# A change to a kernel

A Trainium2 kernel in Tile. Each change is traced through the code before it is run; then its result is given, and at the end why.

## The inputs

From the reference program:

~~~python
D_MODEL = 1024
BATCH = 1
SEQ = 1024
DEPTH = 1
NSA_HEADS = 8
NSA_KV_HEADS = 2
NSA_HEAD_DIM = 64
NSA_GROUP = NSA_HEADS // NSA_KV_HEADS
NSA_WIDTH = NSA_HEADS * NSA_HEAD_DIM
NSA_KV_WIDTH = NSA_KV_HEADS * NSA_HEAD_DIM
CMP_BLOCK = 32
CMP_STRIDE = 16
CMP_HIDDEN = 256
SEL_BLOCK = 64
N_SELECT = 8
WINDOW = 512
QUERY_BLOCK = 64
GDN_HEADS = 4
GDN_HEAD_DIM = 128
GDN_WIDTH = GDN_HEADS * GDN_HEAD_DIM
GDN_CONV = 4
GDN_CHUNK = 64
MIX_WIDTH = NSA_WIDTH + GDN_WIDTH
D_FF = 2816
FFN_CONV = 3
EPS = 1e-6
SPLIT_SIZES = (NSA_WIDTH, 6 * NSA_KV_WIDTH, 3 * NSA_HEADS, 3 * GDN_WIDTH, GDN_WIDTH, GDN_HEADS, GDN_HEADS)
IN_WIDTH = sum(SPLIT_SIZES)
SPLIT_POINTS = tuple(int(v) for v in np.cumsum(SPLIT_SIZES)[:-1])
kernel_name = "hymba_nsa_gdn_convffn"
_drawn_inputs = setup_inputs
def setup_inputs(seed: int = 0) -> dict:
    key = jax.random.key(seed)
    ks = jax.random.split(key, 24)
    L = DEPTH
    f32 = jnp.float32
    nrm = lambda k, shape, scale: jax.random.normal(k, shape, f32) * scale
    dt = jnp.exp(jax.random.uniform(ks[13], (L, GDN_HEADS), f32, np.log(1e-3), np.log(1e-1)))
    return {
        "x": nrm(ks[0], (BATCH, SEQ, D_MODEL), 1.0),
        "norm_mix": 1.0 + nrm(ks[1], (L, D_MODEL), 0.02),
        "w_in": nrm(ks[2], (L, D_MODEL, IN_WIDTH), D_MODEL ** -0.5),
        "cmp_pos_k": nrm(ks[3], (L, CMP_BLOCK, NSA_HEAD_DIM), 0.1),
        "cmp_pos_v": nrm(ks[4], (L, CMP_BLOCK, NSA_HEAD_DIM), 0.1),
        "cmp_k_w1": nrm(ks[5], (L, CMP_BLOCK * NSA_HEAD_DIM, CMP_HIDDEN), (CMP_BLOCK * NSA_HEAD_DIM) ** -0.5),
        "cmp_k_b1": nrm(ks[6], (L, CMP_HIDDEN), 0.01),
        "cmp_k_w2": nrm(ks[7], (L, CMP_HIDDEN, NSA_HEAD_DIM), CMP_HIDDEN ** -0.5),
        "cmp_v_w1": nrm(ks[8], (L, CMP_BLOCK * NSA_HEAD_DIM, CMP_HIDDEN), (CMP_BLOCK * NSA_HEAD_DIM) ** -0.5),
        "cmp_v_b1": nrm(ks[9], (L, CMP_HIDDEN), 0.01),
        "cmp_v_w2": nrm(ks[10], (L, CMP_HIDDEN, NSA_HEAD_DIM), CMP_HIDDEN ** -0.5),
        "nsa_norm": 1.0 + nrm(ks[11], (L, NSA_WIDTH), 0.02),
        "gdn_conv": nrm(ks[12], (L, GDN_CONV, 3 * GDN_WIDTH), GDN_CONV ** -0.5),
        "gdn_a_log": jnp.log(jax.random.uniform(ks[14], (L, GDN_HEADS), f32, 1.0, 16.0)),
        "gdn_dt_bias": dt + jnp.log(-jnp.expm1(-dt)),
        "gdn_norm": 1.0 + nrm(ks[15], (L, GDN_HEAD_DIM), 0.02),
        "w_out": nrm(ks[16], (L, MIX_WIDTH, D_MODEL), MIX_WIDTH ** -0.5),
        "norm_ffn": 1.0 + nrm(ks[17], (L, D_MODEL), 0.02),
        "ffn_up": nrm(ks[18], (L, D_MODEL, 2 * D_FF), D_MODEL ** -0.5),
        "ffn_conv": nrm(ks[19], (L, FFN_CONV, 2 * D_FF), FFN_CONV ** -0.5),
        "ffn_down": nrm(ks[20], (L, D_FF, D_MODEL), D_FF ** -0.5),
        "norm_final": 1.0 + nrm(ks[21], (D_MODEL,), 0.02),
    }
def setup_inputs(seed=0):
    import zlib
    import numpy as np
    out = dict(_drawn_inputs(seed))
    spreads = {}
    factors = {'cmp_pos_k': 2.844,
     'cmp_k_b1': 8.0,
     'cmp_v_b1': 5.808,
     'nsa_norm': 4.494,
     'gdn_norm': 8.0,
     'norm_ffn': 4.633,
     'norm_final': 2.748}
    for name, (base, spread) in spreads.items():
        noise = np.random.default_rng([zlib.crc32(name.encode()), seed]).standard_normal(out[name].shape)
        drawn = base * np.exp(spread * noise) if base else spread * noise
        out[name] = jnp.asarray(drawn.astype(out[name].dtype))
    for name, factor in factors.items():
        out[name] = (out[name] * factor).astype(out[name].dtype)
    return out
~~~

## The kernel

This version passes the check below. Parts that the changes do not touch are left out, as marked.

~~~python
from contextlib import ExitStack
import numpy as np
import concourse.bass as bass
import concourse.tile as tile
from concourse import mybir
from concourse._compat import with_exitstack
F32 = mybir.dt.float32
F32R = mybir.dt.float32r
AF = mybir.ActivationFunctionType
ALU = mybir.AluOpType
AX = mybir.AxisListType
PSUM = bass.MemoryType.PSUM
DRAM = bass.MemoryType.DRAM
P = 128
SEQ = 1024
NT = SEQ // P
DM = 1024
NK = DM // P
D_FF = 2816
NFF = D_FF // P
EPS = 1e-6
NEG = -1.0e30
V_NMIX, V_NNSA, V_NGDN, V_NFFN = 0, 8, 12, 13
V_GCONV = 21
V_FCONV = V_GCONV + 12 * 4
V_B1 = V_FCONV + 44 * 3
V_POS = V_B1 + 4
V_END = V_POS + 32
C_ID, C_U, C_CO, C_C0, C_C1, C_GM, C_DM, C_ZI = 0, 128, 256, 384, 512, 640, 704, 768
C_WM = 1024
C_CM = C_WM + 640
C_RV = C_CM + NT * 64
C_SK = C_RV + 1
C_SA = C_SK + 4 * 16
C_END = C_SA + 4 * 16
def shape_constants():
# ... lines 37 to 53 left out
    n = np.arange(64)
    for t in range(NT):
        q = t * P + i
        c[:, C_CM + t * 64:C_CM + (t + 1) * 64] = np.where(16 * n[None, :] + 31 <= q[:, None], 0.0, NEG)
    c[:, C_RV] = i >= 31
    j = np.arange(16)[None, :]
    for t in range(4, NT):
        cur = (2 * t + i // 64)[:, None]
        forced = (j == 0) | (j == cur) | (j == cur - 1)
# ... lines 63 to 66 left out
ORDER = (7, 6, 5, 4, 3, 2, 1, 0)
EARLY = 4
HALVES = ((1, (7, 6, 5, 4)), (0, (3, 2, 1, 0)))
class Ctx:
    pass
def interleave(gens, part=None):
    live = [[0, n, g] for g, n in gens]
    while live:
        e = min(live, key=lambda e: (e[0] + 0.5) / e[1])
        e[0] += 1
        if next(e[2], live) is live or (e[2] is part and e[0] >= e[1]):
            live.remove(e)
def bc(ap, axis, n):
    ap = ap.unsqueeze(axis)
    shape = list(ap.shape)
    shape[axis] = n
    return ap.broadcast_to(shape)
def split_weight(K, src, n=1024, low=None, pool=None, tags=("wh", "wl"), bufs=None, wr=None):
    nc = K.nc
    raw = (wr or K.wr).tile([P, n], F32, name="w_raw", tag="raw")
    nc.sync.dma_start(raw, src)
    pool, bufs = pool or K.wp, bufs or 2
    wh = pool.tile([P, n], F32R, name="w_h", tag=tags[0], bufs=bufs)
    nc.scalar.activation(wh, raw, AF.Copy)
    wl = pool.tile([P, n], F32R, name="w_l", tag=tags[1], bufs=bufs)
    (low or nc.gpsimd).tensor_tensor(out=wl, in0=raw, in1=wh.bitcast(F32), op=ALU.subtract)
    return wh, wl
def mm3(nc, out, terms):
    n = len(terms)
    for i, (ah, al, bh, bl) in enumerate(terms):
        nc.tensor.matmul(out, ah, bh, start=(i == 0), stop=False)
        nc.tensor.matmul(out, ah, bl, start=False, stop=False)
        nc.tensor.matmul(out, al, bh, start=False, stop=(i == n - 1))
def rsqrt_col(K, out, in_, n, scale, bias):
    nc = K.nc
    nc.vector.tensor_scalar(out=out, in0=in_, scalar1=scale, scalar2=bias, op0=ALU.mult, op1=ALU.add)
    nc.gpsimd.tensor_tensor(out=out, in0=out, in1=K.mhalf[:, 0:n], op=ALU.pow)
def norm_transpose(K, tiles, get_tile, put, pool, psum, tag, banks, xtile=None):
# ... lines 105 to 107 left out
    def transpose(k, j):
        if k not in ps:
            ps[k] = psum.tile([P, 512], F32, name="nt_ps", tag=tag)
        nc.tensor.transpose(ps[k][:, j * P:(j + 1) * P], xs[j][:, k * P:(k + 1) * P], K.ident)
    for i in tiles:
        j = i % 4
        xt = get_tile(i)
        xn = xtile(j) if xtile else pool.tile([P, DM], F32, name="nt_xn", tag="nt_xn", bufs=5)
        norm_tile(K, xt, xn, pool)
        xs[j] = xn
        for k in range(min(NK, banks)):
            transpose(k, j)
    for k in range(NK):
# ... lines 121 to 124 left out
def norm_tile(K, xt, xn, pool):
    nc = K.nc
    ss = pool.tile([P, 1], F32, name="nt_ss", tag="ss", bufs=4)
    nc.scalar.activation(xn, xt, AF.Square, accum_out=ss)
    rs = pool.tile([P, 1], F32, name="nt_rs", tag="rs", bufs=4)
    rsqrt_col(K, rs, ss, 1, 1.0 / DM, EPS)
    nc.vector.tensor_scalar(out=xn, in0=xt, scalar1=rs, scalar2=None, op0=ALU.mult)
def norm_one(K, xt, pool, psum, put):
    xn = pool.tile([P, DM], F32, name="nt_xn", tag="nt_xn", bufs=5)
    norm_tile(K, xt, xn, pool)
    for k0 in range(0, NK, 4):
        ps = psum.tile([P, 4, P], F32, name="nt_ps", tag="px")
        for k in range(4):
            K.nc.tensor.transpose(ps[:, k, :], xn[:, (k0 + k) * P:(k0 + k + 1) * P], K.ident)
        for k in range(4):
            put(k0 + k, ps[:, k, :])
def put_parts(K, h, l, ps, g):
    K.nc.scalar.activation(h, ps, AF.Copy, scale=g)
    K.nc.vector.scalar_tensor_tensor(out=l, in0=ps, scalar=g, in1=h.bitcast(F32), op0=ALU.mult, op1=ALU.subtract)
def proj_block(K, w, b):
    wh, wl = w
    ps = K.pp.tile([P, 512], F32, name="proj_ps", tag="proj")
    d = slice(b * 512, (b + 1) * 512)
    mm3(K.nc, ps, [(wh[:, k * P:(k + 1) * P], wl[:, k * P:(k + 1) * P], K.hH[:, k, d], K.hL[:, k, d])
                   for k in range(NK)])
    return ps
def gdn_gates(K, b):
# ... lines 152 to 154 left out
    t = lambda n, shape=(P, 4, 4): tp.tile(list(shape), F32, name=n, tag=n)
# ... lines 156 to 184 left out
    ps = K.pg.tile([P, 4, 16], F32, name="g_ps", tag="ga", bufs=1)
# ... lines 186 to 190 left out
    pt = K.pg.tile([16, P], F32, name="g_pt", tag="ga", bufs=1)
# ... lines 192 to 195 left out
def transposed(K, src):
    ps = K.pg.tile([P, 4, P], F32, name="tr_ps", tag="ga", bufs=1)
    for h in range(4):
        K.nc.tensor.transpose(ps[:, h, :], src[:, h, :], K.ident)
    return ps
def junk(K):
    return K.gt.tile([P, P], F32, name="junk", tag="junk")
def gdn_pre(K, p):
    nc = K.nc
    sts = []
    ug = K.gt.tile([P, 8, 64], F32, name="ug", tag="ug", bufs=1)
    nc.gpsimd.tensor_tensor(out=ug, in0=bc(K.gmask, 1, 8), in1=bc(K.g[:, 8 * p:8 * p + 8], 2, 64), op=ALU.mult)
    dps = K.pg.tile([P, 8, 64], F32, name="nd_ps", tag="ga", bufs=1)
    nc.tensor.matmul(dps, K.cst[:, C_CO - P:C_CO], ug, start=True, stop=True)
    nc.scalar.activation(ug, dps, AF.Exp)
    for t in (2 * p, 2 * p + 1):
        st = Ctx()
        sts.append(st)
        kq = K.gl.tile([P, 2, 4, P], F32, name="kq", tag="kq", bufs=4)
        nc.sync.dma_start(kq, K.d_kqv[:, 0:2, :, t * P:(t + 1) * P])
        sm = K.gs.tile([P, 8, 4], F32, name="sm", tag="sm", bufs=8)
        dt = ug[:, t % 2 * 4:t % 2 * 4 + 4]
        kk = K.pg.tile([P, 4, 2, 64], F32, name="kk_ps", tag="ga", bufs=1)
        B = K.gp.tile([P, 4, 64], F32, name="B", tag="B")
# ... lines 220 to 234 left out
        at = K.gp.tile([P, 4, 64], F32, name="at", tag="at", bufs=6)
# ... lines 236 to 243 left out
def gdn_scale(K, t, st):
# ... lines 245 to 248 left out
    vT = K.gl.tile([P, 4, P], F32, name="vT", tag="vT", bufs=1)
    nc.sync.dma_start(vT, K.d_kqv[:, 2, :, tok])
    gb = K.gl.tile([P, 4, P], F32, name="gb", tag="gb", bufs=1)
# ... lines 252 to 256 left out
    keg = K.gp.tile([P, 4, P], F32, name="keg", tag="keg", bufs=2)
    nc.vector.tensor_tensor(out=keg, in0=kp, in1=bc(K.eg[:, hs], 2, P), op=ALU.mult)
    kt = K.gp.tile([P, 4, P], F32, name="kt", tag="kt")
    nc.vector.tensor_tensor(out=kt, in0=kp, in1=bc(sm[:, 4, :], 2, P), op=ALU.mult)
    vp = transposed(K, vT)
    vv = K.gp.tile([P, 4, P], F32, name="vv", tag="vv")
    nc.vector.tensor_tensor(out=vv, in0=vp, in1=bc(sm[:, 3, :], 2, P), op=ALU.mult)
    wq = K.gp.tile([P, 4, 2 * P], F32, name="wq", tag="wq")
    nc.gpsimd.tensor_tensor(out=wq[:, :, 64:192], in0=st.kq[:, 1], in1=gb, op=ALU.mult)
    st.kt, st.wq, st.keg, st.vv = kt, wq, keg, vv
def gdn_blocks(K, p):
    nc = K.nc
    db, dz = K.d_blk[p % 2], K.d_z[p % 2]
    bb = K.gt.tile([P, 32, 32], F32, name="bb", tag="bb")
    nc.sync.dma_start(bb, bc(db.rearrange("t b h j i -> (t b h) j i"), 1, 4))
    z = K.gt.tile([P, 8, 32], F32, name="zb", tag="zb")
    nc.vector.tensor_copy(z, K.zinit)
    for j in range(31):
        na, n = min(8, j + 1), 31 - j
        tmp = K.gt.tile([P, 8, 32], F32, name="ztmp", tag="ztmp", bufs=1)
        nc.vector.tensor_tensor(out=tmp[:, 0:na, 0:n], in0=bc(z[:, 0:na, j], 2, n), in1=bc(bb[:, j, j + 1:32], 1, na),
# ... lines 278 to 281 left out
def gdn_solve(K, t, st):
# ... lines 283 to 291 left out
    qps = K.pg.tile([P, 4, 32], F32, name="q_ps", tag="gb", bufs=2)
# ... lines 293 to 298 left out
    xps = K.pg.tile([P, 4, 32], F32, name="x_ps", tag="gb", bufs=2)
# ... lines 300 to 306 left out
    ups = K.pg.tile([P, 4, P], F32, name="u_ps", tag="gb", bufs=2)
    for h in range(4):
        nc.tensor.matmul(ups[:, h, :], Z[:, h, :], vv[:, h, :], start=True, stop=True)
    wps = K.pg.tile([P, 4, P], F32, name="w_ps", tag="gb", bufs=2)
# ... lines 311 to 316 left out
def gdn_scan(K, t, st):
    nc = K.nc
    o = st.u
    o2 = K.ps.tile([P, 4, P], F32, name="o_ps", tag="so")
    ab = K.gt.tile([P, 4, 2, 64], F32, name="ab", tag="ab", bufs=1)
    nc.gpsimd.tensor_tensor(out=ab, in0=bc(st.at, 2, 2), in1=bc(K.cst[:, 0:P].rearrange("p (c i) -> p c i", c=2), 1, 4),
                            op=ALU.mult)
    vn = K.gt.tile([P, 4, P], F32, name="vn", tag="vn", bufs=1)
    for c in range(2):
        r = slice(64 * c, 64 * c + 64)
        ro = slice(64 - 64 * c, 128 - 64 * c)
        m = K.ps.tile([P, 4, P], F32, name="m_ps", tag="sm")
# ... lines 329 to 332 left out
        S = K.gt.tile([P, 4, P], F32, name="S", tag="S", bufs=2)
        nc.gpsimd.tensor_tensor(out=S, in0=K.S, in1=bc(K.egl[:, c, t * 4:(t + 1) * 4], 2, P), op=ALU.mult)
        s2 = K.ps.tile([P, 4, P], F32, name="s_ps", tag="ss")
# ... lines 336 to 338 left out
        K.S = S
# ... lines 340 to 343 left out
def gdn_out(K, t, st):
# ... lines 345 to 353 left out
    ps = K.pg.tile([P, 4, P], F32, name="ot_ps", tag="gb", bufs=2)
# ... lines 355 to 357 left out
    mx = K.gl.tile([P, 4, P], F32, name="zT", tag="zT", bufs=1)
# ... lines 359 to 364 left out
def conv_block(K, ct, b):
# ... lines 366 to 368 left out
    raw = K.scr.tile([P, 3 + 512], F32, name="cv_raw", tag="cv_raw")
    if b == 0:
        nc.gpsimd.memset(raw[:, 0:3], 0.0)
    else:
        nc.gpsimd.tensor_copy(raw[:, 0:3], K.tail[:, ct, :])
    nc.scalar.activation(raw[:, 3:], ps, AF.Copy)
    if b == 0:
        nc.gpsimd.tensor_copy(K.tail[:, ct, :], raw[:, 512:515])
    tap = lambda j: K.vec[:, V_GCONV + ct * 4 + j:V_GCONV + ct * 4 + j + 1]
    acc = K.scr.tile([P, 512], F32, name="cv_acc", tag="cv_acc")
    nc.scalar.activation(acc, ps, AF.Copy, scale=tap(3))
    for j in (2, 1, 0):
        nc.vector.scalar_tensor_tensor(out=acc, in0=raw[:, j:j + 512], scalar=tap(j), in1=acc,
                                       op0=ALU.mult, op1=ALU.add)
    th = K.scr.tile([P, 512], F32, name="cv_th", tag="cv_th")
# ... lines 384 to 386 left out
def value_block(K, tiles, ws, pool, psum):
    nc = K.nc
    for i in tiles:
        ps = psum.tile([P, 288], F32, name="vg_ps", tag="vg")
# ... lines 391 to 397 left out
        vs = pool.tile([P, 256], F32, name="vs", tag="vs")
# ... lines 399 to 401 left out
def value_weights(K, pool, j):
    nc = K.nc
    n = min(3, NK - 3 * j) * 288
    return split_weight(K, K.A["w_vg"][:, j * 864:j * 864 + n], n, nc.gpsimd if j else nc.vector, pool, ("vh", "vl"), 3, pool)
def z_tile(K, h):
    nc = K.nc
    w = split_weight(K, K.A["w_z"][h])
    for b in range(2):
        ps = proj_block(K, w, b)
        th = K.scr.tile([P, 512], F32, name="z_th", tag="cv_th")
        nc.scalar.activation(th, ps, AF.Tanh, scale=0.5)
        nc.vector.scalar_tensor_tensor(out=th, in0=th, scalar=1.0, in1=ps, op0=ALU.add, op1=ALU.mult)
        nc.sync.dma_start(K.d_z_act[:, h, b * 512:(b + 1) * 512], th)
def phase_in(K, ctx):
    nc, tc, A = K.nc, K.tc, K.A
    K.pp = ctx.enter_context(tc.tile_pool(name="pp", bufs=2, space=PSUM))
    hp = ctx.enter_context(tc.tile_pool(name="hT", bufs=1, side="right"))
    K.hH = hp.tile([P, NK, SEQ], F32R, name="hH")
    K.hL = hp.tile([P, NK, SEQ], F32R, name="hL")
    with ExitStack() as st:
        px = st.enter_context(tc.tile_pool(name="px", bufs=4, space=PSUM))
        pv = st.enter_context(tc.tile_pool(name="pv", bufs=2, space=PSUM))
        xp = st.enter_context(tc.tile_pool(name="xp", bufs=1, side="right"))
        def get_x(i):
            xt = xp.tile([P, DM], F32, name="xt", tag="xt", bufs=4)
            nc.sync.dma_start(xt, A["x"][i * P:(i + 1) * P, :])
            return xt
        vw = st.enter_context(tc.tile_pool(name="vw", bufs=3, side="right"))
        vsp = st.enter_context(tc.tile_pool(name="vs", bufs=2, side="right"))
# ... lines 431 to 441 left out
        wt = pv.tile([P, 288], F32, name="warm", tag="vg")
# ... lines 443 to 454 left out
    K.scr = scr.enter_context(tc.tile_pool(name="scr", bufs=2, side="right"))
    with ExitStack() as st:
        K.pg = st.enter_context(tc.tile_pool(name="pg", bufs=2, space=PSUM))
        K.ps = st.enter_context(tc.tile_pool(name="psc", bufs=1, space=PSUM))
        mk = lambda n, b: st.enter_context(tc.tile_pool(name=n, bufs=b, side="right"))
        K.gl, K.gp, K.gs, K.gt, gx = mk("gl", 2), mk("gp", 4), mk("gsm", 1), mk("gt", 1), mk("gx", 1)
        K.Zx = []
        for i in range(2):
            K.Zx.append(gx.tile([P, 4, P], F32, name=f"Zx{i}"))
        K.zt = gx.tile([P, 4, 32], F32, name="zt")
        K.qs = gx.tile([P, 4, 32], F32, name="qs")
        for tl in K.Zx + [K.qs]:
            nc.gpsimd.memset(tl, 0.0)
        K.tail = gx.tile([P, 12, 3], F32, name="tail")
        S = K.gt.tile([P, 4, P], F32, name="S", tag="S", bufs=2)
        nc.vector.memset(S, 0.0)
        K.S = S
# ... lines 472 to 479 left out
        for _ in range(4):
            next(fill)
        with tc.high_priority(offset=1200):
            sts = []
            pair = lambda p: [(K, t, sts[t]) for t in (2 * p, 2 * p + 1) if 0 <= t < NT]
            for p in range(-2, NT // 2):
                if p + 2 < NT // 2:
                    sts += gdn_pre(K, p + 2)
                    gdn_blocks(K, p + 2)
# ... lines 489 to 498 left out
    mk = lambda n, b, **kw: K.lctx.enter_context(tc.tile_pool(name=n, bufs=b, **kw))
    kp, vp, K.aq = mk("ks", 1), mk("vst", 1), mk("aq", 2)
    K.kst = [[kp.tile([P, SEQ], F32R, name=f"kst{w}{g}") for g in range(2)] for w in range(2)]
    K.vst = vp.tile([P, NT, 2, 2, P], F32R, name="vst")
    K.cat = vp.tile([P, C_END - C_WM], F32, name="cat")
    nc.sync.dma_start(K.cat, A["consts"][:, C_WM:])
    vr = scr.enter_context(tc.tile_pool(name="vraw", bufs=4, side="right"))
    for j in range(4):
        raw = vr.tile([P, 2, 2, 2, 64], F32, name="v_raw", tag="v_raw")
        nc.sync.dma_start(raw.rearrange("p t b g d -> p t (b g d)"), K.d_v[:, 2 * j:2 * j + 2, :])
        d = slice(2 * j, 2 * j + 2)
        nc.scalar.activation(K.vst[:, d, :, :, 0:64], raw, AF.Copy)
        nc.gpsimd.tensor_tensor(out=K.vst[:, d, :, :, 64:128], in0=raw, in1=K.vst[:, d, :, :, 0:64].bitcast(F32),
                                op=ALU.subtract)
    wk = scr.enter_context(tc.tile_pool(name="wk", bufs=2))
    for w in (1, 0):
        evac_k(K, w, split_weight(K, A["w_ks"][w], pool=wk))
    K.q0 = [query_parts(K, i) for i in ORDER[:2]]
    K.wo = out_weights(K, 0)
def interlaced(K, pool):
    blocks = [compress(K, which, pool) for which in range(2)]
    for step in "z0 z1 z2 z3 c0 q0 c0 c0 c1 q1 c1 c1 q2 q3".split():
        if step[0] == "z":
            z_tile(K, int(step[1]))
        elif step[0] == "q":
            evac_q(K, int(step[1]))
        else:
            next(blocks[int(step[1])], None)
        yield
def evac_q(K, c):
    nc = K.nc
    w = split_weight(K, K.A["w_q"][c])
    for b in range(2):
        ps = proj_block(K, w, b)
        qh = K.scr.tile([P, 512], F32R, name="q_h", tag="cv_th")
        nc.scalar.activation(qh, ps, AF.Copy, scale=0.125)
        ql = K.scr.tile([P, 512], F32R, name="q_l", tag="cv_acc")
        nc.vector.scalar_tensor_tensor(out=ql, in0=ps, scalar=0.125, in1=qh.bitcast(F32), op0=ALU.mult, op1=ALU.subtract)
        for n, q in enumerate((qh, ql)):
            nc.sync.dma_start(K.d_q[:, c, 4 * b:4 * b + 4, n, :], q.bitcast(F32).rearrange("p (t i) -> p t i", i=P))
def evac_k(K, which, w):
    nc = K.nc
    for b in range(2):
        ps = proj_block(K, w, b)
        for g in range(2):
            ks = K.kst[which][g][:, b * 512:(b + 1) * 512]
            src = ps[64 * g:64 * g + 64, :]
            nc.scalar.activation(ks[0:64], src, AF.Copy)
            nc.vector.tensor_tensor(out=ks[64:128], in0=src, in1=ks[0:64].bitcast(F32), op=ALU.subtract)
def compress(K, which, pool):
    nc, A = K.nc, K.A
    w = split_weight(K, A["w_kc"][which])
    T = pool.tile([P, 8, 130], F32, name="cmp_T", tag="cmp_T", bufs=1)
# ... lines 552 to 563 left out
    x = pool.tile([P, 2, P], F32, name="cmp_x", tag="cmp_x", bufs=1)
    bias = pool.tile([P, 2], F32, name="cmp_b", tag="cmp_b", bufs=1)
    th = pool.tile([P, 2, P], F32, name="cmp_t", tag="cmp_t", bufs=1)
    for j in range(2):
        yield
        hp = K.pp.tile([P, 129], F32, name="cmp_ps", tag="proj")
        for o in range(2):
            w1 = K.wr.tile([P, 8, P], F32, name="w1_raw", tag="raw")
# ... lines 572 to 583 left out
    w2 = pool.tile([P, 2, 64], F32, name="w2", tag="w2", bufs=1)
    nc.sync.dma_start(w2, A["w2"][which])
    if which == 0:
        kp = K.pp.tile([64, P], F32, name="kc_ps", tag="proj")
        for j in range(2):
            nc.tensor.matmul(kp, w2[:, j, :], x[:, j, :], start=(j == 0), stop=(j == 1))
        for h in range(2):
            src = kp[:, 64 * h:64 * h + 64]
            nc.scalar.activation(K.kc[0:64, h], src, AF.Copy, scale=0.5)
            nc.vector.scalar_tensor_tensor(out=K.kc[64:128, h], in0=src, scalar=0.5, in1=K.kc[0:64, h].bitcast(F32),
                                           op0=ALU.mult, op1=ALU.subtract)
    else:
        for h in range(2):
            vp = K.pp.tile([64, 64], F32, name="vc_ps", tag="proj")
# ... lines 598 to 602 left out
def query_parts(K, i):
    q = K.aq.tile([P, 2, 4, 2, P], F32R, name="qT", tag="qT")
    for par in range(2):
        for half in range(2):
            K.nc.sync.dma_start(q[64 * half:64 * half + 64, par].bitcast(F32), K.d_q[64 * par:64 * par + 64, :, i])
    return q
def select(K, i, g, q, U):
# ... lines 610 to 612 left out
    sums = K.asm.tile([P, 3, 4], F32, name="sums", tag="sums", bufs=3)
    nmax = K.asm.tile([P, 3, 4], F32, name="nmax", tag="nmax", bufs=3)
    fac = K.asm.tile([P, 3, 4], F32, name="fac", tag="fac", bufs=3)
# ... lines 616 to 618 left out
    sc = K.p_s.tile([P, 4, 64], F32, name="sc_ps", tag="s")
# ... lines 620 to 622 left out
    pc = K.ap.tile([P, 4, 64], F32, name="pc", tag="pc", bufs=3)
    cmask = K.cat[:, C_CM - C_WM + i * 64:C_CM - C_WM + (i + 1) * 64]
    for h in range(4):
        nm = nmax[:, 0, h:h + 1]
        nc.vector.tensor_tensor_reduce(out=pc[:, h, :], in0=sc[:, h, :], in1=cmask, op0=ALU.add, op1=ALU.min,
                                       scale=-1.0, scalar=-NEG, accum_out=nm)
        nc.scalar.activation(pc[:, h, :], pc[:, h, :], AF.Exp, scale=-1.0, bias=nm, accum_out=sums[:, 0, h:h + 1])
# ... lines 630 to 637 left out
    else:
        scale(nc.vector, fac[:, 0, :])
        imp = K.asm.tile([P, 65], F32, name="imp", tag="imp")
        nc.gpsimd.memset(imp[:, 0:1], 0.0)
        nc.vector.tensor_reduce(out=imp[:, 1:65], in_=pc.rearrange("p h n -> p n h"), axis=AX.X, op=ALU.add)
        s = K.asm.tile([P, 16], F32, name="score", tag="score")
# ... lines 644 to 648 left out
        m8 = K.asm.tile([P, 8], F32, name="m8", tag="m8")
        nc.vector.max(out=m8, in_=s)
        eq = K.asm.tile([P, 16], F32, name="eq", tag="eq")
        gt = K.asm.tile([P, 16], F32, name="gt", tag="gt")
        cnt = K.asm.tile([P, 16], F32, name="cnt", tag="cnt")
# ... lines 654 to 658 left out
        bm = K.asm.tile([P, 16], F32, name="bm", tag="bm", bufs=3)
# ... lines 660 to 665 left out
def scores(K, i, g, U):
# ... lines 667 to 670 left out
    def branch(which, lo, hi, h, parts):
# ... lines 672 to 675 left out
        if h % m == 0:
            shared[which] = (K.aps if which else K.ap).tile([P, full], F32, name=nm_, tag=nm_, bufs=(5, 7)[which])
# ... lines 678 to 683 left out
        while c0 < hi:
            c1 = min(hi, c0 + step)
            ps = K.p_s.tile([P, c1 - c0], F32, name="s_ps", tag="s")
            ks = K.kst[0 if which else 1][g]
            nc.tensor.matmul(ps, qH(h), ks[:, c0:c1], start=True, stop=False)
            nc.tensor.matmul(ps, qL(h), ks[:, c0:c1], start=False, stop=True)
            for (a, b, m) in parts:
                a, b = max(a, c0), min(b, c1)
                if a >= b:
                    continue
                o, ii, mm = p[:, a - lo:b - lo], ps[:, a - c0:b - c0], m(a, b)
                if len(mm.shape) == 3:
                    o = o.rearrange("p (j k) -> p j k", k=64)
                    ii = ii.rearrange("p (j k) -> p j k", k=64)
                nc.vector.tensor_tensor_reduce(out=o, in0=ii, in1=mm, op0=ALU.add, op1=ALU.min, scale=-1.0,
                                               scalar=(-NEG if first else nm), accum_out=nm)
                first = False
# ... lines 701 to 728 left out
def values(K, i, g, U):
    nc = K.nc
    pc, pw, pn, lo = U.pc, U.pw, U.pn, U.lo
    po = K.p_o.tile([P, 4, P], F32, name="po", tag="po")
# ... lines 733 to 737 left out
    for n, (src, v, kk) in enumerate(jobs):
        pt = K.p_t.tile([P, 4, P], F32, name="pt", tag="pt")
        for h in range(4):
            nc.tensor.transpose(pt[0:kk, h, :], src[h], K.ident)
        ph = K.apl.tile([P, 4, P], F32R, name="ph", tag="ph", bufs=3)
        pl = K.apl.tile([P, 4, P], F32R, name="pl", tag="pl", bufs=3)
# ... lines 744 to 748 left out
    if i < 4:
        lo_ = K.apl.tile([64, 4, P], F32, name="po_s", tag="po_s", bufs=1)
# ... lines 751 to 755 left out
    hh = K.apl.tile([64, 2, 4, P], F32, name="po_s", tag="po_s", bufs=1)
# ... lines 757 to 761 left out
def nsa_norm(K, i, o):
    nc = K.nc
    sq = K.an.tile([P, 4, P], F32, name="sq", tag="sq")
# ... lines 765 to 768 left out
    ps = K.p_s.tile([P, 1], F32, name="nrm_ps", tag="s")
    nc.tensor.matmul(ps, sq[:, 0], K.ones[:, 0:1], start=True, stop=True)
    r1 = K.an.tile([P, 1], F32, name="r1", tag="r1")
    rsqrt_col(K, r1, ps, 1, 1.0 / 512.0, EPS)
    dg = K.an.tile([P, P], F32, name="dg", tag="dg")
    nc.gpsimd.tensor_scalar(out=dg, in0=K.ident, scalar1=r1, scalar2=1.0, op0=ALU.mult, op1=ALU.mult)
    yield
    rp = K.p_s.tile([P, P], F32, name="rs_ps", tag="s")
    nc.tensor.matmul(rp, K.ones, dg, start=True, stop=True)
    rs = K.an.tile([P, P], F32, name="rs", tag="rs")
# ... lines 779 to 784 left out
def out_weights(K, n):
    return [split_weight(K, K.A["w_out"][n, kp]) for kp in (2, 3)]
def out_gdn(K):
    nc = K.nc
    for n in range(2):
        ws = out_weights(K, n) if n else K.wo
        for i in range(NT):
            mh = K.og.tile([P, 4, 2 * P], F32R, name="mg", tag="mg", bufs=2)
            nc.sync.dma_start(mh.bitcast(F32), K.d_mix[i])
            ps = K.p_t.tile([P, 512], F32, name="og_ps", tag="pt")
            mm3(nc, ps, [(mh[:, k, 0:P], mh[:, k, P:2 * P], ws[k // 2][0][:, (k % 2) * 512:(k % 2) * 512 + 512],
                          ws[k // 2][1][:, (k % 2) * 512:(k % 2) * 512 + 512]) for k in range(4)])
            y = K.og.tile([P, 512], F32, name="og", tag="og", bufs=2)
            nc.sync.dma_start(y, K.A["x"][i * P:(i + 1) * P, n * 512:n * 512 + 512])
            nc.vector.tensor_tensor(out=y, in0=ps, in1=y, op=ALU.add)
            nc.sync.dma_start(K.d_x1[i, :, n * 512:n * 512 + 512], y)
            yield
def out_nsa(K):
    nc = K.nc
    for i in ORDER[:EARLY]:
        tok = slice(i * P, (i + 1) * P)
        mh = K.og.tile([P, 4, 2 * P], F32R, name="mg", tag="mg", bufs=2)
        nc.scalar.activation(mh[:, :, 0:P], K.mix[:, :, tok], AF.Copy)
        nc.gpsimd.tensor_tensor(out=mh[:, :, P:2 * P], in0=K.mix[:, :, tok], in1=mh[:, :, 0:P].bitcast(F32), op=ALU.subtract)
        for n in range(2):
            ws = K.ws[n]
            ps = K.p_t.tile([P, 512], F32, name="og_ps", tag="pt")
            mm3(nc, ps, [(mh[:, k, 0:P], mh[:, k, P:2 * P], ws[k // 2][0][:, (k % 2) * 512:(k % 2) * 512 + 512],
                          ws[k // 2][1][:, (k % 2) * 512:(k % 2) * 512 + 512]) for k in range(4)])
            y = K.og.tile([P, 512], F32, name="og", tag="og", bufs=2)
            nc.sync.dma_start(y, K.d_x1[i, :, n * 512:n * 512 + 512])
            nc.vector.tensor_tensor(out=y, in0=ps, in1=y, op=ALU.add)
            nc.sync.dma_start(K.d_x1[i, :, n * 512:n * 512 + 512], y)
            yield
def phase_attend(K, ctx):
    nc, tc = K.nc, K.tc
    mk = lambda n, b, **kw: ctx.enter_context(tc.tile_pool(name=n, bufs=b, **kw))
# ... lines 822 to 828 left out
    for n in range(-3, 2 * NT + 1):
        todo = []
        if n + 3 < 2 * NT:
            U = Ctx()
            j, U.g = (n + 3) // 2, (n + 3) % 2
            U.i = ORDER[j]
            U.oT = K.an.tile([P, 4, P], F32, name="oT", tag="oT", bufs=3) if U.g == 0 else units[-1].oT
            units.append(U)
            todo.append((select(K, U.i, U.g, qs[j], U), 2))
        if 0 <= n + 1 < 2 * NT:
            U = units[n + 1]
            todo.append((scores(K, U.i, U.g, U), 12))
        if 0 <= n < 2 * NT:
            U = units[n]
            todo.append((values(K, U.i, U.g, U), 1 + min(5, U.i + 1) + U.i + 1))
        if norm is not None:
            todo.append((norm, 3))
            norm = None
        if n == 10:
            og = out_nsa(K)
        todo.append((og, (2 if n < 10 else 1) if n < 2 * NT else 20))
        interleave(todo, og)
        if n == 8:
            K.ws = [[split_weight(K, K.A["w_out"][0, kp]) for kp in range(2)],
                    [split_weight(K, K.A["w_out"][1, kp], pool=K.wn, tags=("oh", "ol"), bufs=2) for kp in range(2)]]
        j = (n + 4) // 2
        if j < NT and len(qs) <= j:
            qs.append(query_parts(K, ORDER[j]))
        if n >= 0 and n % 2:
            norm = nsa_norm(K, units[n].i, units[n].oT)
def phase_out(K):
    nc, tc, A = K.nc, K.tc, K.A
    with ExitStack() as st:
        xp = st.enter_context(tc.tile_pool(name="xo", bufs=2, side="right"))
        po = st.enter_context(tc.tile_pool(name="po4", bufs=4, space=PSUM))
        px = st.enter_context(tc.tile_pool(name="pn2", bufs=4, space=PSUM))
        ws = K.ws
        for b, tiles in HALVES:
            for i in tiles:
                tok = slice(i * P, (i + 1) * P)
                K.x1[i] = row_tile(K, i % 4)
                if i in ORDER[:EARLY]:
                    nc.sync.dma_start(K.x1[i], K.d_x1[i])
                    continue
                mh = xp.tile([P, 4, P], F32R, name="mh", tag="mh")
                ml = xp.tile([P, 4, P], F32R, name="ml", tag="ml")
# ... lines 875 to 878 left out
                xr = xp.tile([P, DM], F32, name="x_res", tag="x_res")
                nc.sync.dma_start(xr, K.d_x1[i])
                for n in range(2):
                    cs = slice(n * 512, n * 512 + 512)
                    ps = po.tile([P, 512], F32, name="out_ps", tag="out")
                    mm3(nc, ps, [(mh[:, k], ml[:, k], ws[n][k // 2][0][:, (k % 2) * 512:(k % 2) * 512 + 512],
                                  ws[n][k // 2][1][:, (k % 2) * 512:(k % 2) * 512 + 512]) for k in range(4)])
                    nc.vector.tensor_tensor(out=K.x1[i][:, cs], in0=ps, in1=xr[:, cs], op=ALU.add)
                nc.sync.dma_start(K.d_x1[i], K.x1[i])
            if b:
                norm_transpose(K, tiles, lambda j: K.x1[j],
# ... lines 890 to 892 left out
def row_tile(K, j):
    n = ("ga", "f_g", "f_u", "ga", "f_g", "f_u", "ga", "acc")[j]
    return K.fw.tile([P, 2 + SEQ], F32, name=n, tag=n, bufs={"ga": 3, "acc": 1}.get(n, 2))[:, 2:]
def norm_second(K):
    nc, tc = K.nc, K.tc
    K.T = [None] * 4
    for j in (1, 2, 0, 3):
        h3 = K.late_pools.enter_context(tc.tile_pool(name=f"h3{j}", bufs=1))
        K.T[j] = [tuple(h3.tile([P, 512], F32R, name=f"t{n}{j}{k}") for n in "hl") for k in range(4)]
    K.us = K.late_pools.enter_context(tc.tile_pool(name="us", bufs=4, side="right"))
    st = ExitStack()
    sp = st.enter_context(tc.tile_pool(name="sums", bufs=1, side="right"))
    px = st.enter_context(tc.tile_pool(name="pn3", bufs=4, space=PSUM))
    b12, s1 = [None] * 4, [None] * 4
    scr = lambda n, bufs: sp.tile([P, 512], F32, name=n, tag=n, bufs=bufs)
    def split(j, k, src):
        h, l = K.T[j][k]
        nc.scalar.activation(h, src, AF.Copy)
        (nc.vector if j == 1 else nc.gpsimd).tensor_tensor(out=l, in0=src, in1=h.bitcast(F32), op=ALU.subtract)
    def add(out, x, j, k, op0, op1):
        nc.vector.tensor_tensor(out=out, in0=x, in1=K.D[j][k][0].bitcast(F32), op=op0)
        nc.vector.tensor_tensor(out=out, in0=out, in1=K.D[j][k][1].bitcast(F32), op=op1)
    def put(k, ps):
        g = K.vec[:, V_NFFN + k:V_NFFN + k + 1]
        if k < 4:
            put_parts(K, *K.T[3][k], ps, g)
            b12[k] = scr("b12", 4)
            nc.scalar.activation(b12[k], ps, AF.Copy, scale=g)
            return
        k -= 4
        put_parts(K, *K.D[2][k], ps, g)
        s2 = s1[k] = scr("s1", 4)
        nc.vector.scalar_tensor_tensor(out=s2, in0=ps, scalar=g, in1=b12[k], op0=ALU.mult, op1=ALU.subtract)
    norm_transpose(K, HALVES[1][1], lambda j: K.x1[j], put, K.fw, px, "px", 4, lambda j: row_tile(K, 4 + j))
    def late():
        for k in range(4):
            split(2, k, s1[k])
            add(b12[k], b12[k], 0, k, ALU.subtract, ALU.subtract)
            split(0, k, b12[k])
            add(s1[k], s1[k], 0, k, ALU.add, ALU.add)
            split(1, k, s1[k])
        st.close()
    def late3(gps):
        for k in range(4):
            w = row_tile(K, 0)[:, 0:512]
            src = [t.bitcast(F32) for t in (K.D[1][k][0], *K.T[1][k], K.D[1][k][1])]
            nc.vector.tensor_tensor(out=w, in0=src[0], in1=src[1], op=ALU.subtract)
            nc.gpsimd.tensor_tensor(out=w, in0=w, in1=src[2], op=ALU.subtract)
            nc.vector.tensor_tensor(out=w, in0=w, in1=src[3], op=ALU.add)
            with tc.issue_after(gps.ins):
                split(3, k, w)
    K.late, K.late3 = late, late3
def mm_more(nc, out, terms, first):
    n = len(terms)
    mm = lambda a, b, start, stop: nc.tensor.matmul(out, a, b, start=start, stop=stop, skip_group_check=not first)
    for i, (ah, al, bh, bl) in enumerate(terms):
        mm(ah, bh, first and i == 0, False)
        mm(ah, bl, False, False)
        mm(al, bh, False, i == n - 1)
def phase_up(K, ctx):
    nc, tc, A = K.nc, K.tc, K.A
    fw, fp = K.fw, K.fp
    t0, t1 = (slice(2 + 512 * b, 514 + 512 * b) for b, _ in HALVES)
    def load(pool, src):
        w = pool.tile([P, DM], F32, name="w_raw", tag="raw", bufs=2)
        nc.sync.dma_start(w, src)
        return w
    def split(src, eng, n=1024):
        h = K.us.tile([P, n], F32R, name="op_h", tag="oh")
        nc.scalar.activation(h, src, AF.Copy)
        l = K.us.tile([P, n], F32R, name="op_l", tag="ol")
        K.last_split = eng.tensor_tensor(out=l, in0=src, in1=h.bitcast(F32), op=ALU.subtract)
        return [(h[:, c:c + 512], l[:, c:c + 512]) for c in range(0, n, 512)]
    D, T = K.D, K.T
    def product(ps, a, b, first=True):
        mm_more(nc, ps, [(a[0][:, k * P:(k + 1) * P], a[1][:, k * P:(k + 1) * P], *b[k]) for k in range(4)], first)
    bank = lambda n: fp.tile([P, 512], F32, name="up_ps", tag=n, bufs=2)
    def comb(out, x, y, op):
        nc.vector.tensor_tensor(out=out, in0=x, in1=y, op=op)
    def copy(out, ps):
        nc.scalar.activation(out, ps, AF.Copy)
    def rows():
        fg, fu = (fw.tile([P, 2 + SEQ], F32, name=n, tag=n, bufs=2) for n in ("f_g", "f_u"))
        nc.gpsimd.memset(fg[:, 0:2], 0.0)
        nc.gpsimd.memset(fu[:, 0:2], 0.0)
        return fg, fu
    def plain(f):
        rg, ru = load(K.wr, A["w_up"][f]), load(K.wr, A["w_up"][NFF + f])
        fg, fu = rows()
        with tc.issue_after(K.gate.ins):
            o = split(rg, nc.gpsimd) + split(ru, nc.gpsimd)
        halves = (t0, (D[0], D[1])), (t1, (T[3], D[2]))
        for dst, c in halves[::-1] if f else halves:
            for out, n in ((fg, 0), (fu, 2)):
                ps = bank("xz"[n // 2])
                product(ps, o[n], c[0])
                product(ps, o[n + 1], c[1], False)
                copy(out[:, dst], ps)
            if f and dst is t1:
                K.late3(K.last_split)
        if f == 0:
            K.late()
        return fg, fu
    def prepare(f):
        rg, ru = load(K.wr, A["w_up"][f]), load(K.fw2, A["w_up"][NFF + f])
        a11, a12, a21, a22 = rg[:, 0:512], rg[:, 512:], ru[:, 0:512], ru[:, 512:]
        o1 = split(rg, nc.gpsimd)
        ss = K.fw2.tile([P, DM], F32, name="ss", tag="ss", bufs=1)
        s2, s3 = ss[:, 0:512], ss[:, 512:]
        comb(s3, a11, a21, ALU.subtract)
        comb(a21, a21, a22, ALU.add)
        comb(s2, a21, a11, ALU.subtract)
        o2 = split(ss, nc.vector)
        o3 = split(ru, nc.vector)
        comb(a12, a12, s2, ALU.subtract)
        o4 = split(a12, nc.vector, 512)
        return (*o1, *o2, *o3, *o4)
    def seven(f, o):
        fg, fu = rows()
        x = bank("x")
        product(x, o[0], D[0])
        copy(fg[:, t0], x)
        z = bank("z")
        product(z, o[1], D[1])
        comb(fg[:, t0], z, fg[:, t0], ALU.add)
        product(x, o[2], T[1], False)
        copy(fu[:, t0], x)
        yield
        z = bank("z")
        product(z, o[3], T[2])
        copy(fu[:, t1], z)
        product(x, o[4], T[0], False)
        comb(fu[:, t1], x, fu[:, t1], ALU.add)
        product(z, o[5], T[3], False)
        comb(fu[:, t0], z, fu[:, t0], ALU.add)
        product(x, o[6], D[2], False)
        copy(fg[:, t1], x)
        yield fg, fu
    def convolve(f, fg, fu):
        ga = row_tile(K, 0)
        acc = row_tile(K, 7)
        for ct, raw, a in ((f, fg, ga), (NFF + f, fu, acc)):
            tap = lambda j: K.vec[:, V_FCONV + ct * 3 + j:V_FCONV + ct * 3 + j + 1]
            nc.scalar.activation(a, raw[:, 2:], AF.Copy, scale=tap(2))
            for j in (1, 0):
                nc.vector.scalar_tensor_tensor(out=a, in0=raw[:, j:j + SEQ], scalar=tap(j), in1=a,
                                               op0=ALU.mult, op1=ALU.add)
            if a is ga:
                nc.scalar.activation(a, a, AF.Silu)
        nc.vector.tensor_tensor(out=ga, in0=ga, in1=acc, op=ALU.mult)
        return ga
    def put_away(j, g0, g1):
        a11, a21, a12, a22 = g0[:, 0:512], g0[:, 512:], g1[:, 0:512], g1[:, 512:]
        s2, s3, s4 = (K.fw2.tile([P, 512], F32, name=n, tag=n, bufs=1) for n in ("so2", "so3", "so4"))
        comb(s3, a11, a21, ALU.subtract)
        comb(a21, a21, a22, ALU.add)
        comb(s2, a21, a11, ALU.subtract)
        comb(s4, a12, s2, ALU.subtract)
        for n, a in enumerate((a11, a12, s2, s3, a21, a22, s4)):
            nc.sync.dma_start(K.d_a[n][:, j], a)
    held = []
    def done(f, r):
        held.append(convolve(f, *r))
        if f % 2:
            put_away(f // 2, *held)
            held.clear()
    for f in range(2):
        r = plain(f)
        if f == 0:
            K.fw2 = K.late_pools.enter_context(tc.tile_pool(name="fw2", bufs=1))
        else:
            ops = prepare(2)
        done(f, r)
    for f in range(2, NFF):
        g = seven(f, ops)
        next(g)
        if f + 1 < NFF:
            ops = prepare(f + 1)
        done(f, next(g))
def phase_down(K, ctx, out):
    nc, tc, A = K.nc, K.tc, K.A
    mk = lambda n, b=1, **kw: ctx.enter_context(tc.tile_pool(name=n, bufs=b, reuse_waits="tile", **kw))
    NJ = NFF // 2
    sps = [mk(f"ds{j}") for j in range(3)]
    xr = mk("dx").tile([P, NT * DM + P], F32, name="x1")[:, 0:NT * DM].rearrange("p (i c) -> p i c", i=NT)
    pairs = [slice(j, min(j + 2, NJ)) for j in range(0, NJ, 2)]
    b11, b21, b12, b22 = quarters = [{} for _ in range(4)]
    sizes = [(q, js) for q in range(4) for js in pairs]
    sizes.insert(8, sizes.pop(11))
    for n, (q, js) in enumerate(sizes):
        if n in (0, 4, 9, 13, 17):
            bp = mk(f"db{n}")
        quarters[q][js.start] = bp.tile([P, js.stop - js.start, 512], F32, name=f"b{q}_{js.start}")
    ap = mk("da", 3, side="right")
    wd = A["w_down"].rearrange("(j r) p c -> r p j c", r=2)
    b = [[(t, js, wd[r][:, js, 512 * c:512 * c + 512]) for js in pairs]
         for t, r, c in ((b11, 0, 0), (b21, 1, 0), (b12, 0, 1), (b22, 1, 1))]
    queue = b[0] + b[1] + [x for p in zip(b[2], b[3]) for x in p]
    def fetch(n):
        for t, js, src in queue[:n]:
            nc.sync.dma_start(t[js.start], src)
        del queue[:n]
    def parts(n, b, js):
        m = js.stop - js.start
        raw = K.wr.tile([P, 2, 512], F32, name="a_raw", tag="raw")[:, 0:m]
        nc.sync.dma_start(raw, K.d_a[n][:, js])
        sps.append(sps.pop(0))
        s = sps[-1].tile([P, 4, 2, 512], F32R, name="d_op", tag="d_op")
        ah, al, bh, bl = (s[:, i, 0:m] for i in range(4))
        nc.scalar.activation(ah, raw, AF.Copy)
        nc.gpsimd.tensor_tensor(out=al, in0=raw, in1=ah.bitcast(F32), op=ALU.subtract)
        nc.scalar.activation(bh, b[js.start], AF.Copy)
        nc.vector.tensor_tensor(out=bl, in0=b[js.start], in1=bh.bitcast(F32), op=ALU.subtract)
        return m, ah, al, bh, bl
    def mm(ps, i, o, first, js):
        m, ah, al, bh, bl = o
        t = slice(i * P, (i + 1) * P)
        one = lambda a, b, start, stop: nc.tensor.matmul(ps, a, b, start=start, stop=stop, skip_group_check=not first)
        for j in range(m):
            one(ah[:, j, t], bh[:, j], first and js is pairs[0] and j == 0, False)
            one(ah[:, j, t], bl[:, j], False, False)
            one(al[:, j, t], bh[:, j], False, js is pairs[-1] and j == m - 1)
    def comb(o, x, y, op, js):
        nc.vector.tensor_tensor(out=o[js.start], in0=x[js.start], in1=y[js.start], op=op)
    def product(n, b, ps, first, before=None):
        for js in pairs:
            if before:
                before(js)
            o = parts(n, b, js)
            fetch(min(n + 1, 2))
            for i in range(4):
                mm(ps[i // 2][:, i % 2], i, o, first, js)
    def add(ps, r, c):
        for h in range(2):
            x = xr[:, 4 * r + 2 * h:4 * r + 2 * h + 2, 512 * c:512 * c + 512]
            nc.vector.tensor_tensor(out=x, in0=x, in1=ps[h], op=ALU.add)
    pxx = ctx.enter_context(tc.tile_pool(name="pdx", bufs=1, space=PSUM, side="right", reuse_waits="tile"))
    X = [pxx.tile([P, 2, 512], F32, name="dn_ps", tag=f"dx{i}") for i in range(2)]
    fetch(3)
    product(0, b11, X, True)
    for i in range(NT):
        nc.sync.dma_start(xr[:, i], K.d_x1[i])
    add(X, 0, 0)
    K.up_psum.close()
    pzz = ctx.enter_context(tc.tile_pool(name="pdz", bufs=1, space=PSUM, reuse_waits="tile"))
    bankz = lambda: [pzz.tile([P, 2, 512], F32, name="dn_ps", tag=f"dz{i}") for i in range(2)]
    Z = bankz()
    product(1, b21, Z, True)
    add(Z, 0, 0)
    def sums(js):
        comb(b12, b22, b12, ALU.subtract, js)
        comb(b11, b12, b11, ALU.add, js)
    product(2, b11, X, False, sums)
    add(X, 1, 0)
    Z = bankz()
    product(3, b12, Z, True)
    add(Z, 1, 1)
    product(4, b12, X, False, lambda js: comb(b12, b22, b11, ALU.subtract, js))
    add(X, 1, 1)
    product(5, b11, Z, False, lambda js: comb(b11, b21, b11, ALU.subtract, js))
    add(Z, 1, 0)
    nf = ap.tile([P, DM], F32, name="nf", bufs=1)
    nc.sync.dma_start(nf, A["norm_final"].broadcast_to([P, DM]))
    sc = ctx.enter_context(tc.tile_pool(name="fin", bufs=4, side="right"))
    def finish(i):
        sq = ap.tile([P, DM], F32, name="sq", tag="sq", bufs=2)
        ss = sc.tile([P, 1], F32, name="ss", tag="ss")
        rs = sc.tile([P, 1], F32, name="rs", tag="rs")
        x = xr[:, i]
        nc.scalar.activation(sq, x, AF.Square, accum_out=ss)
        rsqrt_col(K, rs, ss, 1, 1.0 / DM, EPS)
        nc.vector.scalar_tensor_tensor(out=x, in0=x, scalar=rs, in1=nf, op0=ALU.mult, op1=ALU.mult)
        nc.sync.dma_start(out[i * P:(i + 1) * P, :], x)
    tail = []
    for js in pairs:
        o = parts(6, b22, js)
        if js in pairs[-2:]:
            tail.append((o, js))
            continue
        for i in range(4):
            mm(X[i // 2][:, i % 2], i, o, False, js)
    for i in range(4, NT):
        finish(i)
    for i in range(4):
        for o, js in tail:
            mm(X[i // 2][:, i % 2], i, o, False, js)
        x = xr[:, i, 512:1024]
        nc.vector.tensor_tensor(out=x, in0=x, in1=X[i // 2][:, i % 2], op=ALU.add)
        finish(i)
def load_constants(K):
    nc, A = K.nc, K.A
    nc.sync.dma_start(K.cst, A["consts"][:, P:C_WM])
    nc.sync.dma_start(K.hv, A["headvec"].broadcast_to([P, 8]))
    nc.vector.tensor_scalar(out=K.ngdn, in0=K.vec[:, V_NGDN:V_NGDN + 1], scalar1=0.5, scalar2=None, op0=ALU.mult)
def open_common(K, ctx):
    nc, tc, A = K.nc, K.tc, K.A
    fp = ctx.enter_context(tc.tile_pool(name="vec", bufs=1))
    K.wr = ctx.enter_context(tc.tile_pool(name="wr", bufs=2, side="right"))
    ep = ctx.enter_context(tc.tile_pool(name="early", bufs=1, side="right"))
    cp = K.lctx.enter_context(tc.tile_pool(name="const", bufs=1))
    K.cst = cp.tile([P, C_WM - P], F32, name="cst")
    K.vec = fp.tile([P, V_END], F32, name="vec")
    K.hv = cp.tile([P, 8], F32, name="hv")
    K.ident = ep.tile([P, P], F32, name="ident")
    K.gmask = K.cst[:, C_GM - P:C_GM - P + 64]
    K.dmask = K.cst[:, C_DM - P:C_DM - P + 64]
    K.zinit = K.cst[:, C_ZI - P:C_ZI - P + 256].rearrange("p (a i) -> p a i", a=8)
    K.mhalf = fp.tile([P, 8], F32, name="mhalf")
    nc.vector.memset(K.mhalf, -0.5)
    K.phalf = cp.tile([P, 8], F32, name="phalf")
    nc.vector.memset(K.phalf, 0.5)
    K.ngdn = cp.tile([P, 1], F32, name="ngdn")
    K.G = cp.tile([P, NT, 32], F32, name="G")
    K.sig = cp.tile([P, NT, 28], F32, name="sig")
    for n in ("g", "eg", "egd"):
        setattr(K, n, cp.tile([P, 32], F32, name=n))
    K.kc = cp.tile([P, 2, 64], F32R, name="kc")
    K.vc = cp.tile([64, 2, P], F32R, name="vc")
    K.ones = ep.tile([P, P], F32, name="ones")
    nc.vector.memset(K.ones, 1.0)
    K.egl = cp.tile([P, 2, 32], F32, name="egl")
    dp = ctx.enter_context(tc.tile_pool(name="dram", bufs=1, space=DRAM))
    K.d_kqv = dp.tile([P, 3, 4, SEQ], F32, name="d_kqv")
    K.d_q = dp.tile([P, 4, NT, 2, P], F32, name="d_q")
    K.d_z_act = dp.tile([P, 4, SEQ], F32, name="d_z_act")
    K.d_mix = dp.tile([NT, P, 4, 2 * P], F32, name="d_mix")
    K.d_x1 = dp.tile([NT, P, DM], F32, name="d_x1")
    K.d_a = [dp.tile([P, NFF // 2, 512], F32, name=f"d_a{i}") for i in range(7)]
    K.d_v = dp.tile([P, NT, 256], F32, name="d_v")
    K.d_eg = dp.tile([32, P], F32, name="d_eg")
    K.d_blk = [dp.tile([2, 4, 4, 32, 32], F32, name=f"d_blk{i}") for i in range(2)]
    K.d_z = [dp.tile([2, 4, 4, 32, 32], F32, name=f"d_z{i}") for i in range(2)]
@with_exitstack
def tile_hymba(ctx: ExitStack, tc: tile.TileContext, A, out):
    K = Ctx()
    K.nc, K.tc, K.A = tc.nc, tc, A
    with ExitStack() as mix:
        with ExitStack() as K.lctx:
            open_common(K, ctx)
            K.wp = mix.enter_context(tc.tile_pool(name="wp", bufs=2, side="right"))
            with ExitStack() as st:
                phase_in(K, st)
            ma = mix.enter_context(tc.tile_pool(name="mixa", bufs=1, side="right"))
            K.mix = ma.tile([P, 4, SEQ], F32, name="mix")
            K.wn = mix.enter_context(tc.tile_pool(name="wn", bufs=2, side="right"))
            with ExitStack() as st:
                phase_attend(K, st)
        K.late_pools = ctx.enter_context(ExitStack())
        mk = lambda n: K.late_pools.enter_context(tc.tile_pool(name=n, bufs=1))
        h2, K.fw = [mk(f"h2{j}") for j in range(3)], mk("fw")
        K.x1 = [None] * NT
        K.D = [[(h2[j].tile([P, 512], F32R, name=f"dh{j}{k}"), h2[j].tile([P, 512], F32R, name=f"dl{j}{k}"))
                for k in range(4)] for j in range(3)]
        phase_out(K)
    K.up_psum = ctx.enter_context(ExitStack())
    K.fp = K.up_psum.enter_context(tc.tile_pool(name="fup", bufs=1, space=PSUM))
    norm_second(K)
    phase_up(K, ctx)
    K.late_pools.close()
    phase_down(K, ctx, out)
def lay_out(inp):
    f = lambda n: np.asarray(inp[n])
    out = {}
    out["x"] = f("x").reshape(SEQ, DM)
    w = f("w_in")[0].reshape(NK, P, 3360).transpose(1, 0, 2)
    cols = lambda c0, n: w[:, :, c0:c0 + n]
# ... lines 1259 to 1283 left out
    out["w_up"] = f("ffn_up")[0].reshape(NK, P, 44, P).transpose(2, 1, 0, 3).reshape(44, P, NK * P)
    out["w_down"] = f("ffn_down")[0].reshape(NFF, P, DM)
    out["norm_final"] = f("norm_final").reshape(1, DM)
    out["headvec"] = np.concatenate([f("gdn_a_log")[0], f("gdn_dt_bias")[0]]).reshape(1, 8)
    out["consts"] = shape_constants()
    return {k: np.ascontiguousarray(a) for k, a in out.items()}
_OUTS = [((SEQ, DM), "float32")]
def kernel(**inputs):
# ... lines 1292 to 1294 left out
    arrays, A = {}, {}
    for name, a in lay_out(inputs).items():
        arrays[f"in_{name}_dram"] = a
        A[name] = nc.dram_tensor(f"in_{name}_dram", a.shape, mybir.dt.from_np(a.dtype), kind="ExternalInput").ap()
    out = nc.dram_tensor("out_0_dram", (SEQ, DM), F32, kind="ExternalOutput").ap()
    with tile.TileContext(nc, schedule_with_timeline_sim=True) as tc:
        tile_hymba(tc, A, out)
    r = _run(nc, [arrays], core_ids=[0])
    return r.results[0]["out_0_dram"].reshape(1, SEQ, DM)
~~~

## The check

Each version is built for the chip and then run in the instruction-level simulator with its race detector on. The run must end, and the outputs must be finite and agree with the reference within bounds. A version can fail by a data race, a semaphore race, a deadlock, NaN or inf, wrong values, a read of memory that it has not written, or a refusal by the build. The simulator fills memory that was never written with NaN and refuses most reads of bytes that still belong to an earlier tile. Tile gives a tile its slot at its first write; tiles of one tag take their slots in the order in which the code first writes them, while other ready work may be reordered; a deadlock over slots is found when the kernel is built.

## Change 1, to the kernel above

~~~diff
--- before.py
+++ after.py
@@ -1087,15 +1087,16 @@
     wd = A["w_down"].rearrange("(j r) p c -> r p j c", r=2)
     b = [[(t, js, wd[r][:, js, 512 * c:512 * c + 512]) for js in pairs]
          for t, r, c in ((b11, 0, 0), (b21, 1, 0), (b12, 0, 1), (b22, 1, 1))]
-    queue = b[0] + b[1] + [x for p in zip(b[2], b[3]) for x in p]
+    queue = [(t[js.start], src) for t, js, src in b[0] + b[1]] + [(xr[:, i], K.d_x1[i]) for i in range(NT)]
+    queue += [(t[js.start], src) for p in zip(b[2], b[3]) for t, js, src in p]
     def fetch(n):
-        for t, js, src in queue[:n]:
-            nc.sync.dma_start(t[js.start], src)
+        for dst, src in queue[:n]:
+            nc.sync.dma_start(dst, src)
         del queue[:n]
     def parts(n, b, js):
         m = js.stop - js.start
         raw = K.wr.tile([P, 2, 512], F32, name="a_raw", tag="raw")[:, 0:m]
-        nc.sync.dma_start(raw, K.d_a[n][:, js])
+        K.raw_load = nc.sync.dma_start(raw, K.d_a[n][:, js])
         sps.append(sps.pop(0))
         s = sps[-1].tile([P, 4, 2, 512], F32R, name="d_op", tag="d_op")
         ah, al, bh, bl = (s[:, i, 0:m] for i in range(4))
@@ -1119,7 +1120,8 @@
             if before:
                 before(js)
             o = parts(n, b, js)
-            fetch(min(n + 1, 2))
+            with tc.issue_after(K.raw_load.ins):
+                fetch(2)
             for i in range(4):
                 mm(ps[i // 2][:, i % 2], i, o, first, js)
     def add(ps, r, c):
@@ -1130,8 +1132,6 @@
     X = [pxx.tile([P, 2, 512], F32, name="dn_ps", tag=f"dx{i}") for i in range(2)]
     fetch(3)
     product(0, b11, X, True)
-    for i in range(NT):
-        nc.sync.dma_start(xr[:, i], K.d_x1[i])
     add(X, 0, 0)
     K.up_psum.close()
     pzz = ctx.enter_context(tc.tile_pool(name="pdz", bufs=1, space=PSUM, reuse_waits="tile"))
@@ -1152,7 +1152,8 @@
     product(5, b11, Z, False, lambda js: comb(b11, b21, b11, ALU.subtract, js))
     add(Z, 1, 0)
     nf = ap.tile([P, DM], F32, name="nf", bufs=1)
-    nc.sync.dma_start(nf, A["norm_final"].broadcast_to([P, DM]))
+    with tc.issue_after(K.raw_load.ins):
+        nc.sync.dma_start(nf, A["norm_final"].broadcast_to([P, DM]))
     sc = ctx.enter_context(tc.tile_pool(name="fin", bufs=4, side="right"))
     def finish(i):
         sq = ap.tile([P, DM], F32, name="sq", tag="sq", bufs=2)
~~~

### Trace

1. The diff, in order.
   - `queue`: becomes a list of (destination AP, source) pairs. Its order is b11, b21, then `(xr[:, i], K.d_x1[i])` for eight i, then b12 and b22 alternating.
   - `fetch`: issues `nc.sync.dma_start(dst, src)` for the first n entries.
   - `parts`: keeps the handle of the raw load (tag "raw", pool wr) in `K.raw_load`.
   - `product`: `fetch(min(n + 1, 2))` becomes `fetch(2)` inside `tc.issue_after(K.raw_load.ins)`.
   - The loop of eight x1 loads between `product(0, b11, X, True)` and `add(X, 0, 0)` is removed.
   - The `nf` load goes under `issue_after` as well.
   - PSUM banks, tags, shapes and pools are unchanged.

2. Shapes of the queue entries. `NJ = NFF // 2` is 11, so `pairs` has starts 0, 2, 4, 6, 8, 10, six slices, the last one holding a single j. `t[js.start]` is evaluated when `queue` is built. The `sizes` loop above it has already filled all four dictionaries with 24 tiles, so no key is missing. Each tile is `[P, m, 512]`, and the source `wd[r][:, js, 512*c:512*c+512]` has the same shape. `xr[:, i]` is [128, 1024], and so is `K.d_x1[i]`. Shapes and dtypes agree.

3. Index table. b11 takes indices 0 to 5, b21 takes 6 to 11, x1 rows 0 to 7 take 12 to 19, and b12/b22 pairs take 20 to 31. The total is 32.

4. Does `product(0)` find its operands? `fetch(3)` issues 0, 1, 2. Trip k (k = 0..5) calls `parts` first, which reads `b[js.start]` at index k, with 3 + 2k entries already issued. At k = 0, index 0 against 3 issued; at k = 3, index 3 against 9; at k = 5, index 5 against 13. Every b11 tile is loaded before its read.

5. What has been issued when `product(0)` ends? It is 3 + 6·2 = 15 entries, indices 0 to 14. Indices 12, 13 and 14 are x1 rows 0, 1 and 2. Row 3 is index 15 and is still in the queue.

6. The next line is `add(X, 0, 0)`. Its loop takes h = 0 and h = 1 with `x = xr[:, 4*r + 2*h:4*r + 2*h + 2, 512*c:512*c + 512]`. With r = 0 and c = 0, h = 0 covers rows 0 and 1, and h = 1 covers rows 2 and 3. The instruction is `tensor_tensor(out=x, in0=x, in1=ps[h], op=ALU.add)`, so it reads row 3, columns 0 to 511, in place.

7. Does some other line write row 3 first? The removed loop was the only earlier writer: it issued all eight loads before `add`. The tile "x1" of pool dx is first written by the load of row 0. Nothing else writes `xr` in this phase before `add`; the matmuls write X, and `fetch` is called only from the start and from `product`. No memset touches it. The printed `phase_down` is complete here, so no unseen line can fill row 3.

8. Can scheduling put the row 3 load ahead of the read? The load at index 15 is traced in trip 0 of `product(1)`, after the VectorE add. Dependencies follow the traced order, so the load is a write after that read and after the add's own write, and it must wait for the add. `issue_after` adds only an edge from the raw load to the fetches, both on the sync engine, and does not turn that order around. The read therefore precedes the load on every schedule.

9. What would the bytes hold? Row 3 of `xr` lies in a pool opened after `K.late_pools.close()`, so its bytes either belonged to tiles of earlier phases or were never written. Both cases are refused or show NaN at the read. Had the read gone through, the later load would also have overwritten row 3 and dropped the product term there. That consequence comes after the illegal read.

10. Rows 4 to 7. `product(1)` issues 15 to 26: rows 3 to 7 and indices 20 to 26. `add(Z, 0, 0)` comes after it and again touches rows 0 to 3 only. The first use of rows 4 to 7 is `add(X, 1, 0)` after `product(2)`, so those are loaded in time. Only row 3 is late.

11. b21, b12 and b22. `product(1)` reads indices 6 to 11, all of them issued by then. In `product(2)`, trip k runs `sums(js)` before `parts`, needing indices 20 + 2k and 21 + 2k with 27 + 2k issued, capped at 32. At k = 0 it is 21 against 27; at k = 2, 25 against 31; at k = 5, 31 against 32 issued. These close. Later `fetch(2)` calls slice an empty list and emit nothing.

12. Can the new edges deadlock? In each trip the raw load waits for a "raw" slot (two of them), released by the splits of two trips before. Those splits read b tiles fetched in still earlier trips. The fetch edges run only from a raw load to loads traced after it on the same engine, so they point forward in the trace. The load of `nf` follows the raw load of the last `product(5)` trip, also forward. No cycle appears.

13. Is the DRAM side ordered? `K.d_x1[i]` is written in `phase_out` and read here under its own tile, so Tile's tracking places waits. The Trainium skill's page on DMA engines says that a DMA reading what an earlier one wrote needs the completion semaphore; Tile emits that from the tracked dependency, and moving the loads later keeps it.

14. Weighing. One fault is certain: `add(X, 0, 0)` reads row 3 of `xr` with 15 entries fetched where 16 are needed. It holds on every schedule and comes before any output value could be compared. NaN or wrong values would be later faces of the same read. The forecast is a refused read of memory not written by this tile.

Verdict before the run: it reads memory that it has not written, or goes out of bounds (chance of passing: 3 in 100).

### Result

The version read memory that it had not written, or went out of bounds.

~~~text
RuntimeError: Attempt to read data for sbuf tensor x1_12412 (id: 1759) accessed memory that's potentially conflicting with
  - qT_8051 (line 604, id: 1201)
  - f_u_12136 (line 975, id: 1738)
  - ga_12366 (line 895, id: 1754)
~~~

## Trying a fix

Step 6 found this read. The message's x1_12412 (id 1759) is the `xr` tile; qT_8051 (line 604), f_u_12136 (line 975) and ga_12366 (line 895) are earlier tiles on its bytes. One entry, index 15, must be fetched before `add(X, 0, 0)`.

~~~diff
--- before.py
+++ after.py
@@ -1133,4 +1133,6 @@
     fetch(3)
     product(0, b11, X, True)
+    with tc.issue_after(K.raw_load.ins):
+        fetch(1)
     add(X, 0, 0)
     K.up_psum.close()
~~~

With 16 entries issued before `add(X, 0, 0)`, rows 0 to 3 are all loaded, and the add waits for them. Every later product is one entry further on, rows 4 to 7 included. No tile or space is added, and the new edge points forward from the last raw load. The remaining risk is a slot or ordering fault that the refused read hid; it looks small. Chance of passing: 90 in 100.

The patched version passed the check.

The run confirms that one more entry before `add(X, 0, 0)` lets the kernel pass; the patched version was not run on a chip. It cures the fault and keeps the queue and the edges. Row 3's load is issued only behind the last raw load of `product(0)`; a larger first `fetch` would also supply it. "Every later product is one entry further on" is false: products 3 to 5 find the queue empty in both versions.

## Why change 1 failed

A read in place needs its bytes written through the same tile by an instruction traced before it. Before the change, the loop of eight loads stood between `product(0, b11, X, True)` and `add(X, 0, 0)`, whatever the queue had issued. A chip would be harmed (not run), as the code shows: the add takes old bytes, and the later load overwrites row 3 and drops its X term.

The trace in hindsight. Steps 5 and 6 decided it, and both hold. The result settles step 9's two cases as bytes of earlier tiles. Step 12 is false in "Those splits read b tiles fetched in still earlier trips": the readers that release a "raw" slot are `nc.scalar.activation(ah, raw, AF.Copy)` and the subtract into `al`, which read `raw` and `ah`; only `bh` and `bl` read b. Its finding of no cycle is unaffected. Step 13 is false for rows 4 to 7 in "`K.d_x1[i]` is written in `phase_out`": there the rows in `ORDER[:EARLY]` are only loaded before `continue`, and their writers are `out_gdn` and `out_nsa`; `d_x1` is also one DRAM tile for all rows. Its words "moving the loads later" are false for rows 0 to 2: indices 12 to 14 are traced in trips 4 and 5 of `product(0)`, earlier than the removed loop, though still after every write of `d_x1`. Its finding that the tracked dependency orders the loads is unaffected. The patched version keeps the change's edges, adds one from the last raw load of `product(0)` to the load of row 3, and passed.

To carry over. When a block of loads is moved into a queue that is drained a few entries per trip, count the entries issued before each first read against the index that the read needs, including reads between two products.
